# A change to a kernel

A Trainium2 kernel in Tile. Each change is traced through the code before it is run; then its result is given, and at the end why.

## The inputs

From the reference program:

~~~python
D_MODEL = 1024
BATCH = 1
SEQ = 512
DEPTH = 2
GRID_W = 64
CTX_LEN = 256
N_MIXERS = 3
CHUNK = 128
NORM_EPS = 1e-6
RET_HEADS = 4
RET_QK_DIM = 256
RET_V_DIM = 512
RET_QK_WIDTH = RET_HEADS * RET_QK_DIM
RET_WIDTH = RET_HEADS * RET_V_DIM
ROPE_BASE = 10000.0
GM_WIDTH = 2 * D_MODEL
GM_GROUPS = 8
RW_HEAD = 64
RW_WIDTH = D_MODEL
RW_HEADS = RW_WIDTH // RW_HEAD
RW_LORA = 64
RW_LNX_EPS = 64e-5
N_RET = len(range(0, DEPTH, N_MIXERS))
N_GM = len(range(1, DEPTH, N_MIXERS))
N_RW = len(range(2, DEPTH, N_MIXERS))
kernel_name = 'hybrid_retention_gmlp_rwkv7_prefix_dit'
F32 = jnp.float32
~~~

The reference program's inputs, by name, type and shape:

~~~text
x: float32 [1, 512, 1024]
c: float32 [1, 1024]
ctx: float32 [1, 256, 1024]
c_ctx: float32 [1024]
ada_w: float32 [2, 1024, 3072]
ada_b: float32 [2, 3072]
norm_g: float32 [2, 1024]
final_g: float32 [1024]
ret_w_in: float32 [1, 1024, 6144]
ret_decay: float32 [1, 2, 4]
ret_w_out: float32 [1, 2048, 1024]
gm_w_in: float32 [1, 1024, 6144]
gm_vnorm_g: float32 [1, 2048]
gm_w_s: float32 [1, 8, 128, 128]
gm_b_s: float32 [1, 8, 128]
gm_w_out: float32 [1, 2048, 1024]
rw_mu: float32 [0, 6, 1024]
rw_w_rkvg: float32 [0, 4, 1024, 1024]
rw_w0: float32 [0, 2, 1024]
rw_w1: float32 [0, 2, 1024, 64]
rw_w2: float32 [0, 2, 64, 1024]
rw_a0: float32 [0, 2, 1024]
rw_a1: float32 [0, 2, 1024, 64]
rw_a2: float32 [0, 2, 64, 1024]
rw_k_k: float32 [0, 1024]
rw_k_a: float32 [0, 1024]
rw_r_k: float32 [0, 16, 64]
rw_lnx_g: float32 [0, 1024]
rw_lnx_b: float32 [0, 1024]
rw_w_out: float32 [0, 1024, 1024]
~~~

## The kernel

This version passes the check below. Parts that the changes do not touch are left out, as marked.

~~~python
from contextlib import ExitStack
import concourse.bass as bass
import concourse.tile as tile
from concourse import mybir
from concourse._compat import with_exitstack
F32 = mybir.dt.float32
F32R = mybir.dt.float32r
AF = mybir.ActivationFunctionType
ALU = mybir.AluOpType
AX = mybir.AxisListType
P = 128
D = 1024
KT = D // P
SEQ = 512
CTX = 256
HEADS = 4
NT = SEQ // P
NC_T = CTX // P
NK = NT + NC_T
EPS = 1e-6
XW = SEQ + (NT - 1) * P
CW = SEQ + (NC_T - 1) * P
TW = XW + CW
HS = 256
N_WARM = 10
NOSYNC = mybir.DependencyInfo(mybir.DependencyClass.NoSync, mybir.DependencyReason.DATA)
def f32(ap):
    return ap.bitcast(F32)
class Queue:
    def __init__(self, tc, engine):
        self.tc, self.engine, self.kept, self.pinned = tc, engine, False, False
        self.last = self.recent = None
    def fence(self):
        self.last = self.recent
    def __getattr__(self, name):
        op = getattr(self.engine, name)
        def call(*args, **kw):
            made = op(*args, **kw)
            ins = getattr(made, "ins", made)
            before = self.recent if self.pinned else self.last
            if before is not None:
                self.tc.add_manual_dep(ins, before.name, NOSYNC, reason="order of the text")
            self.recent = ins
            if self.kept:
                self.last = ins
            return made
        return call
@with_exitstack
def hybrid_kernel(ctx, tc, xT_d, cT_d, cv_d, sv_d, rows_d, ada0_d, adag_d, w_d, rope_d, dec_d, ws_d, id_d, out_d):
    nc = tc.nc
    pe, act, dve = (Queue(tc, e) for e in (nc.tensor, nc.scalar, nc.vector))
    sb = ctx.enter_context(tc.tile_pool(name="sb", bufs=1))
    ps = ctx.enter_context(tc.tile_pool(name="ps", bufs=8, space=bass.MemoryType.PSUM))
    dram = ctx.enter_context(tc.tile_pool(name="dram", bufs=1, space=bass.MemoryType.DRAM))
    def st(shape, tag, dt=F32, bufs=1, name=None):
        return sb.tile(shape, dt, tag=tag, name=name or tag, bufs=bufs)
    T2 = 11
    HL = 4
    FORMS = {"kq": 8, "u": 8, "wo": 8, "vz": 24, "v1": 24, "o": 32}
    for tag, size, bufs in (("hl", 2112, HL), ("t2", 512, T2), ("cv", 16, 1),
                            *((f"o{k}", 2048, 1) for k in ("A11", "A12", "A22", "S1", "S2", "S3", "S4")), ("hc", 4096, 1),
                            *((k, 1024, 1) for k in ("g2", "g3", "s0", "s2", "s3", "w4")), ("gate0", 8, 1),
                            *((k, 1024, 1) for k in ("s1", "rope", "w5", "w6", "w0", "w1", "w2", "w3", "w7", "g1", "g0")), ("dec", TW, 1)):
        st([P, size], tag, bufs=bufs, name="room")
    def split_tile(form):
        room = st([P, 2112], "hl", F32R, bufs=HL)
        at = FORMS[form]
        return room[:, at:at + 2048].rearrange("p (s n) -> p s n", s=2)
    def t2(name, shape=(P, 512), dt=F32):
        return st(list(shape), "t2", dt, bufs=T2, name=name)
    def pt(shape=(P, 512), tag="ps"):
        return ps.tile(list(shape), F32, tag=tag, name="pst", bufs=6 if tag == "ps" else 2)
    mm = pe.matmul
    def mm3(out, l, r, first, last):
        (lh, ll), (rh, rl) = l, r
        mm(out, ll, rh, start=first, stop=False, skip_group_check=True)
        mm(out, lh, rl, start=False, stop=False, skip_group_check=True)
        mm(out, lh, rh, start=False, stop=last, skip_group_check=True)
    def split(hl, src, late=None):
        h, l = hl
        act.copy(h, src)
        low = lambda: dve.tensor_tensor(l, src, f32(h), ALU.subtract)
        if late is None:
            low()
        else:
            late.append(low)
    def spill(dst, src):
        nc.gpsimd.dma_start(dst, src)
    def load(dst, src):
        nc.sync.dma_start(dst, src)
    USES = {"B11": ("11",), "B12": ("12",), "T1": ("12", "11"), "T2": ("22", "11"), "B21": ("21",), "T3": ("22", "12"),
            "B22": ("22",), "T4": ("21", "11")}
    AT = {"B11": "11", "B12": "12", "T1": "11", "T2": "11", "B21": "21", "T3": "12", "B22": "22", "T4": "21"}
    WITH = {"B11": "A11", "B21": "A12", "T1": "S1", "T2": "S2", "B22": "S4", "T3": "S3", "T4": "A22"}
    PAIRED = ("B11", "B21", "T1", "T2", "B22", "T3", "T4")
    SINGLE = ("B11", "T1", "T2", "B21", "T3", "B22", "T4")
    class Stream:
        def __init__(self):
            self.items, self.loads, self.raws, self.left, self.tiles = [], [], {}, {}, {}
            self.free, self.stage, self.done, self.sent, self.at = [], 0, 0, 0, -1
            self.gate = self.limit = self.cap = None
        def quad(self, q, names, place=None):
            for name in names:
                self.item(q, name, place)
        def item(self, q, name, place=None):
            self.items.append((q, name, USES[name], AT[name], place))
        def single(self, q, name="plain"):
            self.items.append((q, name, ("w",), "w", None))
        def load(self, key, slots, stage, parts):
            self.loads.append((key, slots, stage, parts))
        def pump_n(self, n):
            self.cap = self.sent + n
            self.pump()
        def pump(self):
            while self.sent < (self.cap or len(self.loads)):
# ... lines 116 to 120 left out
                r = st([P, 1024], ok[0], name="raw")
                for dst, src in parts:
                    load(dst(r), src)
                self.raws[key] = r
                self.left[key] = [ok[0], sum(it[0] == key[0] and key[1] in it[2] for it in self.items)]
                self.sent += 1
        def upto(self, n, late=None):
            while self.done < min(n, self.limit or len(self.items)):
# ... lines 129 to 134 left out
                elif name[0] == "gated":
                    g = self.gate[:, name[1]:name[1] + 512].unsqueeze(1).to_broadcast([P, 2, 512])
                    rr = r.rearrange("p (e n) -> p e n", e=2)
                    dve.tensor_tensor(rr, rr, g, ALU.mult)
# ... lines 139 to 146 left out
        def drop(self, q, uses):
            for u in uses:
                e = self.left[q, u]
                e[1] -= 1
                if not e[1]:
                    self.free.append(e[0])
            self.pump()
        def get(self, ahead=2):
            self.at += 1
            self.upto(self.at + 1 + ahead)
            return self.tiles.pop(self.at)
    Q = Stream()
    W = [f"w{i}" for i in range(7)]
    Q.free += W + ["g0"]
    def narrow_parts(a, b, kh):
        return [(lambda r, s=s: r[:, s * 512:s * 512 + 512], w_d[t][:, kh * 512:kh * 512 + 512]) for s, t in enumerate((a, b))]
    def wide_parts(base, kh, nh):
        return [(lambda r, c=c: r[:, c * 512:c * 512 + 512].rearrange("p (k n) -> p k n", k=2),
                 w_d[base + 2 * kh + c].rearrange("p (k n) -> p k n", k=2)[:, :, nh * HS:nh * HS + HS]) for c in range(2)]
    def parts_of(q, u):
        kind, i = q[0], q[1]
        kh, nh = int(u[0]) - 1, int(u[1]) - 1
        if kind == "kq":
            b = 16 * i + (0 if nh else 2)
            return narrow_parts(b, b + 1, kh)
        if kind == "vz":
            return wide_parts(16 * i + (8 if nh else 4), kh, q[2])
        if kind == "v1":
            return wide_parts(64 + 4 * i, kh, nh)
        return narrow_parts(80 + 2 * i + nh, 96 + 2 * i + nh, kh)
    RAWS = ("11", "12", "22", "21")
    QUADS = (("kq", 0), ("vz", 0, 0), ("vz", 0, 1), ("vz", 1, 0), ("vz", 1, 1), ("kq", 1), ("vz", 2, 0), ("vz", 2, 1),
             ("kq", 2), ("vz", 3, 0), ("kq", 3), ("vz", 3, 1))
    PLAIN = ("B11", "B12", "B21", "B22")
# ... lines 181 to 194 left out
    PROJECTED = len(Q.items)
    def place_at(tag):
        return lambda: st([P, 2, 1024], tag, F32R, name="hl_e")
# ... lines 198 to 205 left out
    def add_out(p):
        for j in range(4):
            q = ("o", 4 * p + j)
            h = j // 2 * 512
            Q.single(q, ("gated", h) if p == 3 else "plain")
            Q.load((q, "w"), W, 2, [(lambda r, e=e: r[:, 512 * e:512 * e + 512], w_d[112 + 4 * p + 2 * (j % 2) + e][:, h:h + 512])
                                    for e in range(2)])
    UZ = 8
# ... lines 214 to 220 left out
    A = {}
    def op(key):
        A[key] = st([P, 2, 4, HS], "o" + key, F32R)
    def keep(key, src, ks=(0, 4)):
        k = slice(*ks)
        split((A[key][:, 0, k, :], A[key][:, 1, k, :]), src[:, k, :])
    def features(bank, a, w, fresh, ks=range(4)):
        for kt in ks:
            r = (a[:, 0, kt, :], a[:, 1, kt, :])
            for s in range(2):
                o = s * 512 + kt * P
                mm3(bank[:, s * HS:s * HS + HS], (w[:, 0, o:o + P], w[:, 1, o:o + P]), r, fresh and kt == 0 and s == 0, kt == 3)
    def tokens(bank, a, w, fresh, ks=range(4)):
        for kt in ks:
            r = (w[:, 0, kt * HS:kt * HS + HS], w[:, 1, kt * HS:kt * HS + HS])
            for t in range(2):
                l = (a[:, 0, kt, t * P:t * P + P], a[:, 1, kt, t * P:t * P + P])
                mm3(bank[:, t * HS:t * HS + HS], l, r, fresh and kt == 0 and t == 0, kt == 3)
    class Product:
        def __init__(self, product, done, side=None):
            self.product, self.done, self.side, self.s = product, done, side, {}
        def snap(self, key, bank):
            t = self.s[key] = t2("snap")
            act.copy(t, bank)
        def plus(self, key, bank, name):
            t = self.s.pop(key)
            dve.tensor_tensor(t, bank, t, ALU.add)
            self.done(name, t)
        def beside(self, name, w):
            if self.side is None:
                return
            if name == "B11":
                self.c = pt()
                self.product(self.c, self.side[:, :, 0:4, :], w, True)
            else:
                self.product(self.c, self.side[:, :, 4:8, :], w, False)
                self.done("c", self.c)
        def run(self, name, w):
            if name == "B11":
                self.x = pt()
            elif name == "B21":
                self.y = pt(tag="tm")
            elif name == "T1":
                self.z = pt(tag="tm")
            bank = getattr(self, {"B21": "y", "T1": "z", "B22": "z"}.get(name, "x"))
            self.product(bank, A[WITH[name]], w, name in ("B11", "B21", "T1"))
# ... lines 267 to 280 left out
            if name in ("B11", "B21"):
                self.beside(name, w)
    pe.kept = True
    ones = st([P, P], "ones")
    dve.memset(ones, 1.0)
    sv = st([P, 112], "sv")
    cv = st([P, KT, 2], "cv")
    ident = st([P, P], "ident")
    eps = st([P, 1], "eps")
    dve.memset(eps, EPS)
    xq = {(t, g): st([P, 4, HS], f"s{2 * t + g}", name="xq") for t in range(2) for g in range(2)}
    cq = [st([P, 4, HS], f"g{2 + g}", name="cq") for g in range(2)]
    def load_x(t):
        for g in range(2):
            load(xq[t, g], xT_d[:, 4 * g:4 * g + 4, t * HS:t * HS + HS])
    ada_w = {}
    ADA_AT = ("oS1", "oS2", "oS4", "oA22", "oS1", "oS2", "oS4", ("w7", "g1"))
    def ada0_load(kb):
        at = ADA_AT[kb]
        if type(at) is str:
            whole = st([P, 2, 1024], at, name="ada_w")
            ada_w[kb] = [whole[:, c] for c in range(2)]
        else:
            ada_w[kb] = [st([P, 1024], tag, name="ada_w") for tag in at]
        for c in range(2):
            load(ada_w[kb][c], ada0_d[2 * kb + c])
    nc.scalar.dma_start(cv, cv_d)
    load(xq[0, 0], xT_d[:, 0:4, 0:HS])
    load(ident, id_d)
    load(xq[0, 1], xT_d[:, 4:8, 0:HS])
    load(sv, sv_d)
    ada0_load(0)
    Q.stage = 1
# ... lines 314 to 316 left out
    for kb in (1, 2, 3):
        ada0_load(kb)
    for g in range(2):
        load(cq[g], cT_d[:, 4 * g:4 * g + 4, :])
    warm = pt()
    def fill(n):
        for i in range(n):
            mm(warm[:, :P], ones, ones, start=True, stop=True, skip_group_check=True)
    fill(N_WARM)
    adab0 = sv[:, 0:32].rearrange("p (s k r) -> p s k r", s=2, r=2)
    g0 = sv[:, 32:48].rearrange("p (k r) -> p k r", r=2)
    gateb0 = sv[:, 48:56]
    adab1 = sv[:, 56:72].rearrange("p (s k) -> p s k", s=2)
    g1 = sv[:, 72:80]
    vg = sv[:, 80:96]
    dlog = sv[:, 96:104]
    cpad = st([P, KT, 32], "cpad")
    dve.memset(cpad, 0.0)
    act.kept = dve.kept = True
    root = st([P, 1], "root")
    act.activation(root, eps, AF.Silu)
# ... lines 338 to 357 left out
    sh0 = st([P, KT, 2], "sh0")
    def squares(pq, s):
        act.activation(t2("junk0"), pq, AF.Square, accum_out=s)
    def flips(src, g, i, s):
        pq = pt()
        for k in range(4):
            pe.transpose(pq[:, k * P:k * P + P], src(4 * g + k, i), ident)
        squares(pq, s[:, g, i:i + 1])
        return pq
    def inverse(s):
        dve.tensor_tensor(s[:, 0, :], s[:, 0, :], s[:, 1, :], ALU.add)
        act.activation(s[:, 1, :], s[:, 0, :], AF.Sqrt, bias=eps, scale=1.0 / D)
        dve.reciprocal(s[:, 1, :], s[:, 1, :])
    def spread(s, name):
        pr = pt((P, HS), tag="tm")
        for i in range(2):
            mm(pr[:, i * P:i * P + P], s[:, 1, i:i + 1].to_broadcast([P, P]), ident, start=True, stop=True)
        rs = st([P, HS], name)
        act.copy(rs, pr)
        return rs
    def ada0_mm(kb):
        pa = pt((P, HS), tag="tm")
        rows = ada_w.pop(kb)
        for k in range(KT):
            j = k % 4
            mm(pa[32 * j:32 * j + 32, :], cpad[:, k, :], rows[k // 4][:, j * HS:j * HS + HS], start=(k < 4), stop=(k >= 4))
        e = t2("adae", (P, HS))
        act.copy(e, pa)
        return e
    def ada0_cols(kb, e):
        pq = pt((P, HS), tag="tm")
        for b in range(2):
            pe.transpose(pq[:, b * P:b * P + P], e[:, b * P:b * P + P], ident)
        s = st([P, 2, 2], "ada_s", bufs=2)
        v = pq.rearrange("p (b g r) -> p b r g", b=2, g=4)
        dve.tensor_reduce(s, v[:, :, 0:2, :], axis=AX.X, op=ALU.add)
        dve.tensor_tensor(gs0[:, kb, :], s[:, 0, :], adab0[:, 1, kb, :], ALU.add)
        dve.tensor_tensor(sh0[:, kb, :], s[:, 1, :], adab0[:, 0, kb, :], ALU.add)
        dve.scalar_tensor_tensor(gs0[:, kb, :], gs0[:, kb, :], 1.0, g0[:, kb, :], ALU.add, ALU.mult)
    hc = st([P, 2, KT, HS], "hc", F32R)
    def shifted(f, b, h, l):
        act.activation(h, f, AF.Identity, bias=b, scale=1.0)
        dve.scalar_tensor_tensor(l, f, b, f32(h), ALU.add, ALU.subtract)
    rope = st([P, 2, SEQ], "rope")
    q_d = [[dram.tile([P, 512], F32, name=f"q{h}{t}", tag=f"q{h}{t}") for t in range(2)] for h in range(HEADS)]
    k_d = [[dram.tile([P, 512], F32, name=f"k{h}{t}", tag=f"k{h}{t}") for t in range(2)] for h in range(HEADS)]
    kc_d = [dram.tile([P, 512], F32, name=f"kc{h}", tag=f"kc{h}") for h in range(HEADS)]
    v_d = [[dram.tile([P, 2, 512], F32, name=f"v{h}{t}", tag=f"v{h}{t}") for t in range(2)] for h in range(HEADS)]
    vc_d = [dram.tile([P, 2, 512], F32, name=f"vc{h}", tag=f"vc{h}") for h in range(HEADS)]
    z_d = [[dram.tile([P, 2, 512], F32, name=f"z{h}{t}", tag=f"z{h}{t}") for t in range(2)] for h in range(HEADS)]
    def settled(c):
        t = t2("snap")
        act.copy(t, c)
        return t
    later = []
    def kq_done(h):
        def done(name, c):
            later.append(lambda: kq_finish(h, name, c))
        return done
    def kq_finish(h, name, c):
        if name == "c":
            spill(kc_d[h], c if h == 0 else settled(c))
            return
        th, dst = int(name[0]) - 1, (k_d, q_d)[int(name[1]) - 1]
        sl = slice(th * HS, th * HS + HS)
        two = lambda x: x.rearrange("p (m t) -> p m t", m=2)
        a, b = t2("rope_a"), t2("rope_b")
        for x, w in ((a, 0), (b, 1)):
            dve.tensor_tensor(two(x), two(c), rope[:, w, sl].unsqueeze(1).to_broadcast([P, 2, HS]), ALU.mult)
        dve.tensor_tensor(a[:, 0:HS], a[:, 0:HS], b[:, HS:], ALU.subtract)
        dve.tensor_tensor(a[:, HS:], a[:, HS:], b[:, 0:HS], ALU.add)
        spill(dst[h][th], a)
    def vz_done(h, fh):
        fs = slice(fh * HS, fh * HS + HS)
        def done(name, c):
            if name in ("11", "21", "c"):
                dst = vc_d[h] if name == "c" else v_d[h][int(name[0]) - 1]
                s = c if name == "11" else settled(c)
                spill(dst[:, :, fs], s.rearrange("p (t n) -> p t n", t=2))
                return
            act.activation(c, c, AF.Silu)
            spill(z_d[h][int(name[0]) - 1][:, :, fs], c.rearrange("p (t n) -> p t n", t=2))
        return done
    def project(q):
        if q[0] == "kq":
            return Product(features, kq_done(q[1]), hc)
        return Product(tokens, vz_done(q[1], q[2]), hc)
    f11, f12, f21, f22 = xq[0, 0], xq[0, 1], xq[1, 0], xq[1, 1]
    rs, sq = {}, {}
    def half_rows(src, g, s):
        for i in range(2):
            flips(src, g, i, s)
    def by_half(src, name, n=0):
        s = sq[name] = st([P, 2, 2], f"sq{name}", name="sq")
        for g in range(2):
            half_rows(src, g, s)
            if g == 0:
                fill(n)
    NAMES = (("A11", "A12"), ("A21", "A22"))
    AT_S3 = {"A21": "oS3"}
    def come(*what, then=None):
        made = []
        for kb, th in what:
            g, k = divmod(kb, 4)
            r = th // 2
            if r:
                f, h, l = cq[g][:, k, :], hc[:, 0, kb, :], hc[:, 1, kb, :]
            else:
                name = NAMES[th][g]
                if k == 0:
                    A[name] = st([P, 2, 4, HS], AT_S3.get(name, "o" + name), F32R)
                f, h, l = xq[th, g][:, k, :], A[name][:, 0, k, :], A[name][:, 1, k, :]
            dve.scalar_tensor_tensor(f, f, gs0[:, kb, r:r + 1], rs[th], ALU.mult, ALU.mult)
            made.append((f, sh0[:, kb, r:r + 1], h, l))
        if then:
            then()
        for f, b, h, l in made:
            act.activation(h, f, AF.Identity, bias=b, scale=1.0)
        for f, b, h, l in made:
            dve.scalar_tensor_tensor(l, f, b, f32(h), ALU.add, ALU.subtract)
    w0, bank = {}, {}
    def plain(kb, th, nhs=range(2)):
        g = kb // 4
        for nh in nhs:
            if th == 0 and kb % 4 == 0:
                w0[g, nh] = Q.get(ahead=0)
        if th == 2:
            if kb == 0:
                bank["c"] = pt()
            features(bank["c"], hc[:, :, 4 * g:4 * g + 4, :], w0[g, 0], g == 0, (kb % 4,))
            return
        for nh in nhs:
            if kb == 0:
                bank[th, nh] = pt()
            features(bank[th, nh], A[NAMES[th][g]], w0[g, nh], g == 0, (kb % 4,))
    half = lambda t: lambda kb, i: xq[t, kb // 4][:, kb % 4, i * P:i * P + P]
    by_half(half(0), 0, 5)
    es = ada0_mm(0)
    inverse(sq[0])
    fill(4)
    rs[0] = spread(sq[0], "rs0")
    ada0_cols(0, es)
    come((0, 0), then=lambda: Q.upto(1))
    by_half(half(1), 1)
    inverse(sq[1])
    plain(0, 0, (0,))
    lows = []
    Q.upto(2, lows)
    fill(5)
    rs[1] = spread(sq[1], "rs1")
    come((0, 1))
    es = ada0_mm(1)
    for low in lows:
        low()
    plain(0, 1, (0,))
    ada0_cols(1, es)
    plain(0, 0, (1,))
    come((1, 0), (1, 1))
    plain(0, 1, (1,))
    es = ada0_mm(2)
    ada0_load(4)
    Q.pump_n(2)
    ada0_load(5)
    load(rope, rope_d)
    shb = st([P, 4], "shb")
    plain_done = kq_done(0)
    held = {}
    def hold(*keys):
        for key in keys:
            i = len(held)
            if i % 2 == 0:
                two = st([P, 2, 512], f"g{1 + i // 2}", name="held")
            else:
                two = held[i - 1]
            held[i] = two
            act.copy(two[:, i % 2, :], bank[key])
            plain_done(key if key == "c" else f"{key[0] + 1}{key[1] + 1}", two[:, i % 2, :])
    sq[2] = st([P, 2, 2], "sq2", name="sq")
    rows_c = lambda kb, i: cq[kb // 4][:, kb % 4, i * P:i * P + P]
    CTX_COME = {4: (0, 1, 2), 5: (3, 4), 6: (5, 6, 7)}
    CTX_PLAIN = {5: (0, 1, 2), 6: (3, 4), 7: (5, 6, 7)}
    for kb in range(1, 8):
        if kb == 3:
            Q.upto(4)
        plain(kb, 0)
        if kb + 1 < 8:
            ada0_cols(kb + 1, es)
            come((kb + 1, 0), (kb + 1, 1))
        if kb in (2, 6, 7):
            Q.upto({2: 3, 6: 5, 7: 6}[kb])
        plain(kb, 1)
        if kb + 2 < 8:
            es = ada0_mm(kb + 2)
        if kb == 2:
            ada0_load(6)
            ada0_load(7)
            Q.cap = None
            Q.pump()
        if kb in (2, 3):
            half_rows(rows_c, kb - 2, sq[2])
        if kb == 3:
            inverse(sq[2])
        if kb == 4:
            rs[2] = spread(sq[2], "dec")
        come(*((k, 2) for k in CTX_COME.get(kb, ())))
        if kb == 7:
            hold((0, 0), (0, 1), (1, 0), (1, 1))
            op("S1")
            dve.tensor_tensor(f22, f21, f22, ALU.add)
            dve.tensor_tensor(shb, sh0[:, 0:4, 0], sh0[:, 4:8, 0], ALU.add)
            for k in range(4):
                shifted(f22[:, k, :], shb[:, k:k + 1], A["S1"][:, 0, k, :], A["S1"][:, 1, k, :])
        for k in CTX_PLAIN.get(kb, ()):
            plain(k, 2)
    hold("c")
    Q.limit = PROJECTED
    act.kept = dve.kept = False
    def sum_s2():
        op("S2")
        dve.tensor_tensor(f22, f22, f11, ALU.subtract)
        for k in range(4):
            shifted(f22[:, k, :], sh0[:, 4 + k, 0:1], A["S2"][:, 0, k, :], A["S2"][:, 1, k, :])
    def sum_s4():
        op("S4")
        dve.tensor_tensor(f12, f12, f22, ALU.subtract)
        keep("S4", f12)
    def sum_s3():
        op("S3")
        dve.tensor_tensor(f11, f11, f21, ALU.subtract)
        keep("S3", f11)
    spot = [0]
    def bg_raw(tags):
        spot[0] += 1
        return st([P, 1024], tags[spot[0] % len(tags)], name="bg")
    def ada_piece(i, tag, tags):
        a = st([P, D], tag, name="ada_a")
        rows = []
        for k in range(KT + 1):
            if k < KT:
                rows.append(bg_raw(tags))
                load(rows[k], adag_d[8 * i + k])
            if k == 0:
                yield None
                continue
            r, c = rows[k - 1], cpad[:, k - 1, 0:1]
            if k == 1:
                dve.tensor_scalar(a, r, c, None, ALU.mult)
            else:
                dve.scalar_tensor_tensor(a, r, c, a, ALU.mult, ALU.add)
            yield None
        yield a
    def columns(a, dst):
        pr = pt(tag="tm")
        for j in range(2):
            mm(pr[32 * j:32 * j + 32, :], ones[:, 0:32], a[:, j * 512:j * 512 + 512], start=True, stop=True)
        e = t2("cole")
        act.copy(e[0:64, :], pr[0:64, :])
        yield
        pq = pt((P, 4, 64), tag="tm")
        for b in range(4):
            pe.transpose(pq[:, b, :], e[0:64, b * P:b * P + P], ident[0:64, 0:64])
        v = pq.rearrange("p b (j r) -> p r j b", r=32)
        dve.tensor_copy(dst.rearrange("p (j b) -> p j b", j=2), v[:, 0, :, :])
    gate0 = st([P, KT], "gate0")
    gs1 = st([P, KT], "gs1")
    sh1 = st([P, KT], "sh1")
    shs = st([P, 4], "shs")
    def background():
        for i in range(4):
            a = None
            for a in ada_piece(i, *(("g1", ("g2", "g3")) if i < 3 else ("oA22", ("w2", "rope")))):
                if a is None:
                    yield
            yield
            if i == 0:
                yield from columns(a, gate0)
                dve.tensor_tensor(gate0, gate0, gateb0, ALU.add)
            elif i == 1:
                yield from columns(a, sh1)
                dve.tensor_tensor(sh1, sh1, adab1[:, 0, :], ALU.add)
                dve.tensor_tensor(shs, sh1[:, 0:4], sh1[:, 4:8], ALU.add)
            elif i == 2:
                yield from columns(a, gs1)
                dve.tensor_tensor(gs1, gs1, adab1[:, 1, :], ALU.add)
                dve.scalar_tensor_tensor(gs1, gs1, 1.0, g1, ALU.add, ALU.mult)
            else:
                gb = st([P, D], "g1", name="gateb1")
                load(gb, rows_d[0:1, :].partition_broadcast(P))
                yield
                for j in range(2):
                    pr = pt(tag="tm")
                    mm(pr, ones, a[:, j * 512:j * 512 + 512], start=True, stop=True)
                    dve.tensor_tensor(gb[:, j * 512:j * 512 + 512], pr, gb[:, j * 512:j * 512 + 512], ALU.add)
                Q.gate = gb
            yield i
    bg = background()
    def aside(work):
        act.pinned = dve.pinned = True
        r = next(work, None)
        act.pinned = dve.pinned = False
        return r
    def step():
        return aside(bg)
    dts = {}
    def decay(h, tags=("w1", "g0")):
        dt = dts[h] = st([P, TW], "dec", name="dt")
        es = []
        for i in range(3):
            for j in range(len(es), min(i + 2, 3)):
                es.append(bg_raw(tags))
                load(es[j], dec_d[2 * j])
            e = es[i]
            act.activation(e[:, 0:512], e[:, 0:512], AF.Exp, scale=lg[:, h:h + 1])
            act.activation(e[:, 512:], e[:, 512:], AF.Exp, scale=lg[:, 4 + h:5 + h])
            n = min(512, max(0, XW - 512 * i))
            o = 512 * i
            if n:
                dve.tensor_tensor(dt[:, o:o + n], e[:, 0:n], e[:, 512:512 + n], ALU.mult)
            if n < 512:
                dve.tensor_tensor(dt[:, o + n:o + 512], e[:, n:512], e[:, 512 + n:], ALU.add)
            if i == 0:
                z = P * (NT - 1)
                dve.tensor_tensor(dt[:, z:z + P], dt[:, z:z + P], ident, ALU.add)
            yield
    qk = {}
    def halves(t):
        h, l = t[:, 0], t[:, 1]
        act.copy(h, f32(l))
        dve.tensor_tensor(l, f32(l), f32(h), ALU.subtract)
    def load_qk(h):
        tags = ("s0", "s1", "s2", "s3", "w3") if h % 2 == 0 else ("w4", "w5", "g2", "g3", "w6")
        srcs = (k_d[h][0], q_d[h][0], k_d[h][1], kc_d[h], q_d[h][1])
        t = []
        for tag, src in zip(tags, srcs):
            t.append(st([P, 2, 2, HS], tag, F32R, name="qk"))
            load(f32(t[-1][:, 1]).rearrange("p a b -> p (a b)"), src)
            if len(t) % 2:
                yield
        for x in t:
            halves(x)
            yield
        qk[h] = (t[1], t[4]), (t[0], t[2]), t[3]
        yield
    wos = {}
    def load_wo(h):
        raws = []
        for c in range(4):
            for j in range(len(raws), min(c + 2, 4)):
                raws.append(st([P, 1024], ("w0", "w7")[j % 2], name="raw"))
                load(raws[j], w_d[16 * h + 12 + j])
            if c == 0:
                yield
            w = split_tile("wo")
            split((w[:, 0, :], w[:, 1, :]), raws[c])
            wos.setdefault(h, []).append(w)
            yield
    vv = {}
    def load_v(h):
        v = []
        for tag, src in zip(("oA11", "oS1", "oS2"), (*v_d[h], vc_d[h])):
            v.append(st([P, 2, 2, 512], tag, F32R, name="v"))
            load(f32(v[-1][:, 1]), src)
            yield
        z = st([P, NT, 512], "oA12", name="z")
        for t in range(2):
            load(z[:, 2 * t:2 * t + 2, :], z_d[h][t])
        yield
        for x in v:
            halves(x)
            yield
        vv[h] = v, z
        yield
    def popped():
        if later:
            later.pop(0)()
    def drained(gen):
        for _ in gen:
            pass
    two = {q: project(q) for q in pair}
    sums = {("B11", 1): sum_s2, ("T1", 0): sum_s4, ("T2", 0): sum_s3, ("B22", 0): decay_logs}
    for name in PAIRED:
        for i, q in enumerate(pair):
            two[q].run(name, Q.get())
            sums.get((name, i), lambda: None)()
        if name not in ("B11", "T1"):
            popped()
    Q.free.remove("g0")
    dec0 = decay(0, ("g0", "s3"))
    pieces = []
    qk0 = load_qk(0)
    v0 = load_v(0)
    for n, q in enumerate(QUADS[3:]):
        pr = project(q)
        for i, name in enumerate(SINGLE):
            pr.run(name, Q.get())
            if i % 2:
                popped()
            if 2 not in pieces and i not in (2, 4):
                pieces.append(step())
            if n == 5 and i % 2 == 0:
                aside(dec0)
            if n >= 6:
                aside(qk0)
            if n == 8:
                aside(v0)
    while later:
        popped()
    drained(dec0)
    drained(qk0)
    drained(v0)
    acc = st([P, KT, SEQ], "hc", name="acc")
    def attend(h, qs, vs):
        q, k, kc = qk.pop(h)
        v, z = vv.pop(h)
        dt = dts[h]
        og = [st([P, 2, 4, HS], tag, F32R, name="og") for tag in ("oS3", "oS4")]
        steps = [(hf, j) for hf in range(2) for j in range(0, NK, 2)]
        ph, po, pend, rest = {}, {}, [], []
        def key(j):
            return (k[j // 2], j % 2) if j < NT else (kc, j - NT)
        def score(hf, j):
            p = pt(tag="tm")
            for o in range(2):
                src, jj = key(j + 1 - o)
                for m in range(2):
                    l = (src[:, 0, m, jj * P:jj * P + P], src[:, 1, m, jj * P:jj * P + P])
                    mm3(p[:, o * HS:o * HS + HS], l, (q[hf][:, 0, m, :], q[hf][:, 1, m, :]), m == 0, m == 1)
            j1 = j + 1
            s0 = hf * HS - P * j1 + P * (NT - 1) if j < NT else XW + hf * HS - P * (j1 - NT) + P * (NC_T - 1)
            base = dt[:, s0:s0 + HS]
            both = bass.AP(base.tensor, base.offset, [base.ap[0], (P, 2), (1, HS)])
            two = lambda x: x.rearrange("p (o t) -> p o t", o=2)
            a = t2("pf")
            dve.scalar_tensor_tensor(two(a), two(p), 1.0 / 16.0, both, ALU.mult, ALU.mult)
            hl = t2("ph", dt=F32R), t2("pl", dt=F32R)
            lows = []
            split(hl, a, lows)
            gated()
            lows[0]()
            if (hf, j) == steps[-1]:
                act.fence()
                dve.fence()
            ph[hf, j] = hl
        def pv(hf, j):
            if j == 0:
                po[hf] = [pt(), pt()]
            h, l = ph.pop((hf, j))
            src = v[j // 2]
            for jj in range(2):
                for t in range(2):
                    o = (1 - jj) * HS + t * P
                    mm3(po[hf][t], (h[:, o:o + P], l[:, o:o + P]), (src[:, 0, jj, :], src[:, 1, jj, :]),
                        j + jj == 0, j + jj == NK - 1)
            if j == NK - 2:
                finish(hf)
        def finish(hf):
            ss = st([P, 2], "ss", bufs=2)
            for t in range(2):
                act.activation(t2("junk"), po[hf][t], AF.Square, accum_out=ss[:, t:t + 1])
            act.activation(ss, ss, AF.Sqrt, bias=eps, scale=1.0 / 512)
            rest.append((hf, ss))
        def gated():
            while rest:
                hf, ss = rest.pop(0)
                dve.reciprocal(ss, ss)
                gts = []
                for t in range(2):
                    g = t2("gt")
                    dve.scalar_tensor_tensor(g, po[hf][t], ss[:, t:t + 1], z[:, 2 * hf + t, :], ALU.mult, ALU.mult)
                    gts.append(g)
                pend.append((hf, gts))
        def flip():
            hf, gts = pend.pop(0)
            for fp in range(2):
                pq = pt()
                for b in range(2):
                    for t in range(2):
                        o = b * HS + t * P
                        pe.transpose(pq[:, o:o + P], gts[t][:, (2 * fp + b) * P:(2 * fp + b) * P + P], ident)
                src = pq.rearrange("p (b t) -> p b t", b=2)
                split((og[hf][:, 0, 2 * fp:2 * fp + 2, :], og[hf][:, 1, 2 * fp:2 * fp + 2, :]), src)
        LAG = 2
        wo = load_wo(h)
        for i in range(len(steps) + LAG):
            if i < len(steps):
                score(*steps[i])
            if i >= LAG:
                pv(*steps[i - LAG])
            aside(qs)
            if i > 4:
                aside(vs)
            if i == len(steps):
                flip()
            if (h, i) == (0, 2):
# ... lines 852 to 859 left out
    def project_out(ws, og, flip, parts, then=None, between=None, prepare=None):
        for hf in range(2):
            sl = slice(hf * HS, hf * HS + HS)
            for c in range(4):
# ... lines 864 to 874 left out
                for mi in range(2):
                    m = 2 * c + mi
                    p = pt((P, HS))
                    for kk in range(4):
                        o = kk * 256 + mi * P
# ... lines 880 to 883 left out
    Q.limit = None
# ... lines 885 to 891 left out
    vt_d = [dram.tile([P, NT, HS], F32, name=f"vt{i}", tag=f"vt{i}") for i in range(8)]
    x1_d = [dram.tile([P, 512], F32, name=f"x1{i}", tag=f"x1{i}") for i in range(8)]
# ... lines 894 to 896 left out
    def half_sum(hf, m):
        if hf == 1:
            sl = slice(hf * HS, hf * HS + HS)
            v = quarter["22"][:, m % 4, :]
            if m < 4:
                act.activation(v, acc[:, m, sl], AF.Copy, scale=gs1[:, m:m + 1])
            else:
                dve.scalar_tensor_tensor(v, acc[:, m, sl], gs1[:, m:m + 1], v, ALU.mult, ALU.add)
    def by_tokens(hf, g):
        for i in range(2):
            t = 2 * hf + i
            pq = pt()
            for k in range(4):
                pe.transpose(pq[:, k * P:k * P + P], acc[:, 4 * g + k, t * P:t * P + P], ident)
            act.activation(t2("junk0"), pq, AF.Square, accum_out=sums[hf][:, g, i:i + 1])
            flipped.append((2 * t + g, pq))
    def residual():
        while flipped:
            i, pq = flipped.pop(0)
            xs = t2("xs")
            act.copy(xs, pq)
            spill(x1_d[i], xs)
    def inverse(hf):
        s = sums[hf]
        dve.tensor_scalar(s[:, 0, :], s[:, 0, :], 1.0 / D, EPS, ALU.mult, ALU.add)
        for i in range(2):
            act.activation(s[:, 1, i:i + 1], s[:, 1, i:i + 1], AF.Sqrt, bias=s[:, 0, i:i + 1], scale=1.0 / D)
        dve.reciprocal(s[:, 1, :], s[:, 1, :])
    def rms(hf):
        pr = pt((P, HS), tag="tm")
        for i in range(2):
            mm(pr[:, i * P:i * P + P], sums[hf][:, 1, i:i + 1].to_broadcast([P, P]), ident, start=True, stop=True)
        rs = st([P, HS], "rs1", name="rs1")
        act.copy(rs, pr)
        return rs.unsqueeze(1).to_broadcast([P, 4, HS])
    def scaled(f, hf, g, rb):
        dve.tensor_tensor(f, acc[:, 4 * g:4 * g + 4, hf * HS:hf * HS + HS], rb, ALU.mult)
        for k in range(4):
            kk = 4 * g + k
            act.activation(f[:, k, :], f[:, k, :], AF.Identity, bias=sh1[:, kk:kk + 1], scale=gs1[:, kk:kk + 1])
# ... lines 937 to 985 left out
    def prepare():
        Q.stage = 2
        Q.free += V1_SLOTS[len(W):] + [w for w in W if w not in Q.free]
        Q.pump()
        Q.upto(Q.at + 1 + 2 + 2)
    project_out(wos.pop(HEADS - 1), og, flip, (), then=half_sum, between=first_half, prepare=prepare)
    bns = st([P, NT, 8, 6], "bns")
    def v1_done(cb):
        def done(name, c):
            if name == "21":
                t = t2("snap")
                act.copy(t, c)
                c = t
            th, nh = int(name[0]) - 1, int(name[1]) - 1
            for t in range(2):
                dve.bn_stats(bns[:, 2 * th + t, 2 * cb + nh, :], c[:, t * HS:t * HS + HS])
            spill(vt_d[2 * cb + nh][:, 2 * th:2 * th + 2, :], c.rearrange("p (t n) -> p t n", t=2))
        return done
    chain = second_half()
# ... lines 1005 to 1013 left out
    bsb = st([P, D], "rope", name="bsb")
    load(bsb, rows_d[2:3, :].partition_broadcast(P))
    wsT = st([P, D], "dec", name="wsT")
    load(wsT, ws_d)
    fg = st([P, D], "g0", name="fg")
    load(fg, rows_d[1:2, :].partition_broadcast(P))
    mv = st([P, NT, 2], "mv")
    for t in range(NT):
# ... lines 1022 to 1028 left out
    def yf(f):
        return ys[f % 6]
    def out1(p):
        for hf in range(2):
            ws = [Q.get() for _ in range(2)]
            pr = {}
            settle()
            if p == 3 and hf == 0:
# ... lines 1037 to 1040 left out
            for t, k in seq:
                if (p, hf, t) == (3, 1, NT - 1):
                    continue
                if k == 0:
                    pr[t] = pt()
                y = yf(4 * p + k)
                w = ws[k // 2][:, :, k % 2 * 512:k % 2 * 512 + 512]
                mm3(pr[t], (y[:, 0, t * P:t * P + P], y[:, 1, t * P:t * P + P]), (w[:, 0, :], w[:, 1, :]), k == 0, k in ends)
                if k in ends:
                    drain(p, t, hf, pr.pop(t))
            if (p, hf) == (3, 1):
                t = NT - 1
                for c in range(2):
                    pq = pt((P, HS))
                    for k in range(4):
                        y = yf(4 * p + k)
                        o = k % 2 * 512 + c * HS
                        w = ws[k // 2][:, :, o:o + HS]
                        mm3(pq, (y[:, 0, t * P:t * P + P], y[:, 1, t * P:t * P + P]), (w[:, 0, :], w[:, 1, :]), k == 0, k == 3)
                    last(t, c, pq)
    def drain(p, t, hf, pr):
        h = slice(hf * 512, hf * 512 + 512)
        s = o1[t][:, h]
        if p == 0:
            act.copy(s, pr)
            return
        dve.tensor_tensor(s, pr, s, ALU.add)
        if p == 2:
            xs = t2("xs")
            load(xs, x1_d[2 * t + hf])
            dve.tensor_tensor(s, s, Q.gate[:, h], ALU.mult)
            dve.tensor_tensor(s, s, xs, ALU.add)
        if p == 3:
            final(t, hf, s, h)
    ends = {}
    def final(t, hf, s, h):
        if hf == 0:
            ends[t] = (st([P, 2], "fss", bufs=4), st([P, D], f"w{t}", name="o"))
        ss, o = ends[t]
        act.activation(t2("junk1"), s, AF.Square, accum_out=ss[:, hf:hf + 1])
        if hf == 0:
            dve.tensor_scalar(ss[:, 0:1], ss[:, 0:1], 1.0 / D, EPS, ALU.mult, ALU.add)
# ... lines 1083 to 1091 left out
        load(rows[:, 512:], o[:, 512:])
    def last(t, c, pq):
        h = slice(512 + c * HS, 512 + c * HS + HS)
        s = o1[t][:, h]
        dve.tensor_tensor(s, pq, s, ALU.add)
        ss, o = ends[t]
        act.activation(t2("junk1", (P, HS)), s, AF.Square, accum_out=ss[:, 1:2])
        dve.tensor_tensor(o[:, h], s, fg[:, h], ALU.mult)
        if c == 0:
# ... lines 1101 to 1110 left out
    def load_vt(i):
        vts[i] = []
        for th in range(2):
            v = t2("vt", (P, 2, HS))
            load(v, vt_d[i][:, 2 * th:2 * th + 2, :])
            vts[i].append(v)
    nb = st([P, NT], "nb")
    dve.scalar_tensor_tensor(nb, mv[:, :, 0], -1.0, rv, ALU.mult, ALU.mult)
    def norm_vt(i):
        for n in range(NT):
            v = vts[i][n // 2][:, n % 2, :]
            act.activation(v, v, AF.Identity, bias=nb[:, n:n + 1], scale=rv[:, n:n + 1])
    owed = []
    def settle():
        if owed:
            dve.fence()
        while owed:
            owed.pop(0)()
    def gate_f(f, pm, mine):
        g = f // 2
        a = t2("ya")
        z1 = t2("yz")
        bb = bsb[:, g * P:g * P + P].unsqueeze(1).to_broadcast([P, NT, P])
        for th in range(2):
# ... lines 1135 to 1145 left out
    for i in range(UZ):
        got, pms = {}, {}
        prod = Product(features, got.__setitem__)
        for name in SINGLE:
# ... lines 1150 to 1157 left out
            if name == "B22":
                for s in range(2):
                    pm = pms[s] = pt()
                    for n in range(NT):
                        mm(pm[:, n * P:n * P + P], vts[i][n // 2][:, n % 2, s * P:s * P + P], wsT[:, i * P:i * P + P], start=True, stop=True)
                owed.append(lambda f=2 * i + 1, pm=pms[1], mine={0: got["12"], 1: got["22"]}: gate_f(f, pm, mine))
        owed.append(lambda f=2 * i, pm=pms[0], mine={0: got["11"], 1: got["21"]}: gate_f(f, pm, mine))
# ... lines 1165 to 1171 left out
    def tiles(w):
        return np.ascontiguousarray(w)
# ... lines 1174 to 1196 left out
    def cols(w, n):
        k, m = w.shape
        return w.reshape(k // P, P, m // n, n).transpose(2, 1, 0, 3)
    def narrow(w):
        return cols(w, P).reshape(-1, P, 1024)
    def wide(w):
        t = w.reshape(4, 2, P, 512).transpose(0, 2, 1, 3)
        return t.reshape(4, P, 1024)
# ... lines 1205 to 1221 left out
def _constants():
# ... lines 1223 to 1233 left out
    e2 = np.concatenate([np.maximum(-d, 0), SEQ - sc + p], axis=1)
    m1 = np.concatenate([d >= 0, np.ones((P, CW), bool)], axis=1)
    m2 = np.concatenate([d <= 0, np.ones((P, CW), bool)], axis=1)
    dec = np.zeros((2 * (TW // 512), P, 1024), f)
    for i in range(TW // 512):
# ... lines 1239 to 1242 left out
_ORDER = ["xT", "cT", "cv", "sv", "rows", "ada0", "adag", "w", "rope", "dec", "ws", "id"]
def kernel(**inputs):
    import numpy as _np
    import concourse.bacc as _bacc
    import concourse.tile as _tile
    from concourse import mybir as _mybir
    from concourse.bass_utils import run_bass_kernel_spmd as _run
# ... lines 1250 to 1253 left out
    for name in _ORDER:
        a = laid[name]
        arrays[f"in_{name}_dram"] = a
        args.append(nc.dram_tensor(f"in_{name}_dram", a.shape, _mybir.dt.from_np(a.dtype), kind="ExternalInput").ap())
    out = nc.dram_tensor("out_0_dram", (SEQ, D), _mybir.dt.float32, kind="ExternalOutput").ap()
# ... lines 1259 to 1263 left out
~~~

## The check

Each version is built for the chip and then run in the instruction-level simulator with its race detector on. The run must end, and the outputs must be finite and agree with the reference within bounds. A version can fail by a data race, a semaphore race, a deadlock, NaN or inf, wrong values, a read of memory that it has not written, or a refusal by the build. The simulator fills memory that was never written with NaN and refuses most reads of bytes that still belong to an earlier tile. Tile gives a tile its slot at its first write; tiles of one tag take their slots in the order in which the code first writes them, while other ready work may be reordered; a deadlock over slots is found when the kernel is built. The race detector takes semaphore waits and drains, with what follows from them, as order. Queue order serves between TensorE's matmuls and transposes, except in the row-tile case below; on another engine it does not order a compute instruction's write after an earlier compute instruction's read, whatever the distance. It also counts as data races, when nothing orders them, two engines on one PSUM bank and 32-partition quadrant, reads included; two matmuls from different row tiles of one tiling mode into one bank and quadrant; and two Pool instructions in which different Q7 cores both read or both write the same 16 partitions, the cores being counted from each operand's start partition. A wait on an engine's compute instruction covers its earlier compute instructions. Most reads of SBUF or PSUM bytes last written under another tensor's name are refused, padding included.

## Change 1, to the kernel above

~~~diff
--- before.py
+++ after.py
@@ -606,28 +606,35 @@
                 dve.scalar_tensor_tensor(a, r, c, a, ALU.mult, ALU.add)
             yield None
         yield a
+    def summed(a):
+        pr = pt((P, HS), tag="tm")
+        for j in range(4):
+            mm(pr[32 * j:32 * j + 32, :], ones[:, 0:32], a[:, j * HS:j * HS + HS], start=True, stop=True)
+        return pr
     def columns(a, dst):
-        pr = pt(tag="tm")
-        for j in range(2):
-            mm(pr[32 * j:32 * j + 32, :], ones[:, 0:32], a[:, j * 512:j * 512 + 512], start=True, stop=True)
-        e = t2("cole")
-        act.copy(e[0:64, :], pr[0:64, :])
+        e = t2("cole", (P, HS))
+        act.copy(e, summed(a))
         yield
-        pq = pt((P, 4, 64), tag="tm")
-        for b in range(4):
-            pe.transpose(pq[:, b, :], e[0:64, b * P:b * P + P], ident[0:64, 0:64])
+        pq = pt((P, 2, P), tag="tm")
+        for b in range(2):
+            pe.transpose(pq[:, b, :], e[:, b * P:b * P + P], ident)
         v = pq.rearrange("p b (j r) -> p r j b", r=32)
-        dve.tensor_copy(dst.rearrange("p (j b) -> p j b", j=2), v[:, 0, :, :])
+        dve.tensor_copy(dst.rearrange("p (j b) -> p j b", j=4), v[:, 0, :, :])
     gate0 = st([P, KT], "gate0")
     gs1 = st([P, KT], "gs1")
     sh1 = st([P, KT], "sh1")
     shs = st([P, 4], "shs")
+    gate_d = dram.tile([1, D], F32, name="gate1", tag="gate1")
     def background():
+        bias1 = st([P, HS], "bias1")
         for i in range(4):
             a = None
             for a in ada_piece(i, *(("g1", ("g2", "g3")) if i < 3 else ("oA22", ("w2", "rope")))):
                 if a is None:
                     yield
+            if i == 3:
+                for j in range(4):
+                    load(bias1[32 * j:32 * j + 32, :], rows_d[0:1, j * HS:j * HS + HS].partition_broadcast(32))
             yield
             if i == 0:
                 yield from columns(a, gate0)
@@ -641,14 +648,13 @@
                 dve.tensor_tensor(gs1, gs1, adab1[:, 1, :], ALU.add)
                 dve.scalar_tensor_tensor(gs1, gs1, 1.0, g1, ALU.add, ALU.mult)
             else:
-                gb = st([P, D], "g1", name="gateb1")
-                load(gb, rows_d[0:1, :].partition_broadcast(P))
+                e = t2("gater", (P, HS))
+                dve.tensor_tensor(e, summed(a), bias1, ALU.add)
+                for j in range(4):
+                    spill(gate_d[:, j * HS:j * HS + HS], e[32 * j:32 * j + 1, :])
                 yield
-                for j in range(2):
-                    pr = pt(tag="tm")
-                    mm(pr, ones, a[:, j * 512:j * 512 + 512], start=True, stop=True)
-                    dve.tensor_tensor(gb[:, j * 512:j * 512 + 512], pr, gb[:, j * 512:j * 512 + 512], ALU.add)
-                Q.gate = gb
+                Q.gate = st([P, D], "g1", name="gate1")
+                load(Q.gate, gate_d[0:1, :].partition_broadcast(P))
             yield i
     bg = background()
     def aside(work):
~~~

### Trace

1. Hunks in order.
 - `summed(a)` is new: one "tm" bank of shape (P, 256) and four matmuls into partitions 32j..32j+31.
 - `columns` now copies all 128 partitions into a t2 tile (P, 256), makes two 128x128 transposes, and rearranges with j=4, b=2.
 - `gate_d` is a new DRAM tile [1, 1024].
 - `bias1 = st([P, HS], "bias1")` is a new SBUF tag, filled by four broadcast loads when i == 3.
 - The last branch now adds the sum and `bias1` into a t2 tile, spills four rows to `gate_d`, yields, and loads `Q.gate` (tag "g1") by broadcast.
 - The old two matmuls and two in-place adds are gone.

2. Are the matmuls of `summed` legal? `ones[:, 0:32]` is stationary with K=128, M=32. The moving operand is `a[:, j * HS:j * HS + HS]`, 256 columns. Outputs start at partitions 0, 32, 64 and 96, at 1 KiB of one 2 KiB bank. All use the full row range, so there are no different row tiles. The Trainium skill's PSUM page says that a starting matmul clears bits per bank and written quadrant, so j=1 does not disturb j=0. `start=True, stop=True` leaves nothing to accumulate. Closed.

3. Is the column order right? For j=0, row 0 of `e` holds columns 0..255; j=2 holds 512..767; j=3 holds 768..1023. Transpose b puts `e[32j+r, b*128+p]` at `pq[p, b, 32j+r]`. With `"p b (j r) -> p r j b"` and r=0, `dst[p, 2j+b]` receives element 256j+128b+p, which is column 128*(2j+b)+p. With j=3, b=1 that is kt=7, the last of eight. `dst` is [P, 8], split 4 by 2. The values agree with the old 2 by 4 split.

4. Does any read in `columns` meet unwritten bytes? All four quadrants of `pr` are written before `act.copy(e, summed(a))`, and the transposes read both halves of `e`. Both transposes cover 256 columns of `pq`. Closed by the four trips of `for j in range(4)`.

5. `columns` and the gate take "tm" banks, of which there are two. `summed` takes one bank, released by the copy or the add; the old branch took two in turn. No live bank waits on a later one. The DVE add has one PSUM input (`summed(a)`) and one SBUF input, both starting at partition 0. Legal.

6. Is `bias1` complete before the add? The loads write rows 32j..32j+31 with `rows_d[0:1, j * HS:...]`, j=0..3, covering every partition and all 256 columns under that tile's name. The add uses the same j to column relation. The row used is 0, as in the old load. Closed.

7. Does the DRAM round trip order itself? `spill(gate_d[:, j * HS:j * HS + HS], e[32 * j:32 * j + 1, :])` writes [1, 256] four times, columns 0..1023. `load(Q.gate, gate_d[0:1, :].partition_broadcast(P))` reads all of it. Both go through a DRAM tile, so the dependency is tracked and the load waits on the Pool queue's DMAs. `q_d` and `vt_d` travel by the same pair of calls. No accumulate or cast is involved; the source dtype is float32 on both sides.

8. Could that wait make a cycle? The load waits on the spills; these wait on the add; the add waits on the matmuls of `a`, whose `adag` rows are loaded earlier in the text, and on the `bias1` loads, also earlier. "g1" is freed by the reads of the third `ada_a`, already in `columns` for i=2. Nothing in this chain waits on a later load. No cycle is seen.

9. Does the step count move? For i=3: nine `None` yields, one yield, one yield inside the branch, then `yield i`. Before: the same. `Q.gate` is set in the last resume in both texts. The callers that drain i=3 are partly left out, but they meet the same number of steps.

10. The remaining question is space: the rooms leave little. In bytes per partition:
 - hl 4 x 8448 = 33792; t2 11 x 2048 = 22528; seven "o" tags 57344; hc 16384; six 4096-byte tags 24576; eleven more 45056; dec 1536 x 4 = 6144. Sum 205824.
 - cv 64, gate0 32, ones 512, sv 448, ident 512, cpad 1024, rs0 1024, rs1 1024, bns 768. Sum 5408, running 211232.
 - Small tiles, each padded to 32 bytes: eps 32, root 32, sh0 64, ada_s 2 x 32, sq0 to sq2 96, shb 32, gs1 32, sh1 32, shs 32, ss 2 x 32, mv 32, nb 32, fss 4 x 32. Sum 672, running 211904.

11. The Trainium skill's SBUF page gives 224 KiB active less 16 KiB of descriptor scratch, about 208 KiB, that is 212992. Before the change 1088 bytes remain above the visible tiles. `bias1` is [128, 256] float32, 1024 bytes under a tag that no other tile has, so 212928 and 64 bytes remain.

12. What else needs room? `gs0` is indexed `gs0[:, kb, :]` for eight kb and two r: 64 bytes if it has its own tag, which reaches 212992 exactly. `lg` is read to column 4+h (32 bytes), `rv` has four columns (32 padded), and `sums[hf]` is a [P, 2, 2] pair. Their allocations are among the left-out lines, so whether each has its own tag is not shown. With own tags for `gs0` and any one of the others, the total passes the limit: about 213120 against 212992.

13. Does the change give room back? The removed `gateb1` shared tag "g1", which the new `Q.gate` still uses. "cole" and "gater" are in t2, whose slot size is set by the 512-column room. `gate_d` is in DRAM. Nothing offsets the 1024 bytes.

14. Weighing. Values, ordering and operand rules close in steps 2 to 9. The one strong suspicion is `bias1 = st([P, HS], "bias1")`: the pool was packed to within about 1 KiB, and the addition exceeds what is left once the unseen small tiles are counted at 32 bytes each. The doubt lies in those unseen tags and in the word "about" of the limit. The forecast is a refusal by the build for lack of SBUF. If it fits, the riskiest access is the broadcast read of `gate_d`, closed by the tracked DRAM tile in step 7.

Verdict before the run: the build refuses it (chance of passing: 36 in 100).

### Result

The version was refused by the build.

~~~text
ValueError: Not enough space for pool "sb" with 208.21875 kb per partition, max_allocated=0 in MemoryType.SB. There was 207.8740234375 kb per partition left
  Pool allocated at kernel.py:52
  line 1266, in kernel: hybrid_kernel(tc, *args, out)
~~~

## Trying a fix

Steps 10 to 14 found this. Pool "sb" wants 208.21875 kb against 207.8740234375, 353 bytes too many, and `bias1` brought 1024. A repair needs a finished tile's room: tag "rs0" has the same [P, HS] shape, and its printed reads end in `come` before `background` starts.

~~~diff
--- before.py
+++ after.py
@@ -627,5 +627,5 @@
     gate_d = dram.tile([1, D], F32, name="gate1", tag="gate1")
     def background():
-        bias1 = st([P, HS], "bias1")
+        bias1 = st([P, HS], "rs0", name="bias1")
         for i in range(4):
             a = None
~~~

Sharing "rs0" removes 1024 bytes per partition and leaves 207.21875 kb, under the limit. The loads wait only for old DVE reads of `rs[0]`, so no slot cycle arises. The remaining risks are a left-out user of "rs0" and a fault in the `gate_d` round trip or the four-row sums that the refusal hid. Steps 2 to 8 close the latter, so a pass is likely. Chance of passing: 86 in 100.

The patched version passed the check.

The run confirms that the space refusal is gone; the patched version was not run on a chip. The patch cures the fault and keeps the whole change, though no run tested the `gate_d` hunk alone. It gives up the independence of the `bias1` loads from the earlier tile. The forecast's "only for old DVE reads" leaves out `act.copy(rs, pr)`, which the release also follows.

## Why change 1 failed

Without `offset=`, every tag's slots add to the pool whether or not their tiles are live together, while tiles of one tag share slots sized to the largest. That sharing is Tile's rule; the exact space comes from the message. Before the change the gate bias was loaded into `gateb1`, under the existing tag "g1", so it asked for no room of its own. The new tag "bias1" asked for 1024 bytes per partition where 671 were left.

On a chip. The build refuses this version, so no program exists and nothing reaches a chip.

The trace in hindsight. Steps 10 to 13 led to the right cause, with the errors in steps 11 and 12 named below. The sum of 211904 bytes recounts correctly.

Step 11: "212992" as the space is false, and so is the same limit in step 12; it is 212863, 129 bytes less. So "1088 bytes remain" is false, since 959 do, and "64 bytes remain" is false too: the visible tiles with `bias1`, 212928, are already 65 over.

Step 12: `gs0` and one other 32-byte tile give 213024, not "about 213120", which needs `gs0`, `lg`, `rv` and both `sums` tiles. The real total is 213216.

Step 12 rested on left-out allocations; the result settles that they take 288 bytes together. The doubt over "about" 208 KiB is settled by the message. The access named in step 14, the `gate_d` broadcast, is kept by the patched version, which passed.

To carry over. When a change adds a tile under a new tag to an almost full pool, add up every tag's slots in bytes against the space left, and treat the 208 KiB figure as approximate: here the build had 129 bytes less.
